# A change to a kernel

A Trainium2 kernel in Tile for eight cores. Each change is traced through the code before it is run; then its result is given, and at the end why.

## The inputs

From the reference program:

~~~python
D_MODEL = 1024
BATCH = 1
SEQ = 256
DEPTH = 2
RET_HEADS = 4
RET_DK = 64
RET_DV = 128
FOX_HEADS = 4
FOX_DH = 64
MEM_HEADS = 4
MEM_DH = 64
MEM_LEN = 256
D_MIX = RET_HEADS * RET_DV + FOX_HEADS * FOX_DH + MEM_HEADS * MEM_DH
RET_CHUNK = 128
Q_BLOCK = 128
D_FF = 2752
N_EXPERTS = 8
TOP_K = 2
ROPE_BASE = 10000.0
EPS = 1e-6
N_DENSE = (DEPTH + 1) // 2
N_MOE = DEPTH // 2
IN_SPLIT = (RET_HEADS * RET_DK, RET_HEADS * RET_DK, RET_HEADS * RET_DV, RET_HEADS * RET_DV,
            FOX_HEADS * FOX_DH, FOX_HEADS * FOX_DH, FOX_HEADS * FOX_DH, FOX_HEADS,
            MEM_HEADS * MEM_DH)
IN_COLS = sum(IN_SPLIT)
kernel_name = "hybrid_retention_fox_memory_moe_trunk"
_drawn_inputs = setup_float32
def setup_float32(seed: int = 0) -> dict:
    key = jax.random.key(0)
    ks = jax.random.split(key, 22)
    f32 = jnp.float32
    def w(k, shape, fan_in):
        return jax.random.normal(k, shape, f32) * (fan_in ** -0.5)
    def gain(k, shape):
        return 1.0 + 0.02 * jax.random.normal(k, shape, f32)
    return {
        "x": jax.random.normal(ks[0], (BATCH, SEQ, D_MODEL), f32),
        "mem": jax.random.normal(ks[1], (BATCH, MEM_LEN, D_MODEL), f32),
        "attn_norm_g": gain(ks[2], (DEPTH, D_MODEL)),
        "w_in": w(ks[3], (DEPTH, D_MODEL, IN_COLS), D_MODEL),
        "forget_bias": jax.random.uniform(ks[4], (DEPTH, FOX_HEADS), f32, minval=1.0, maxval=3.0),
        "fox_q_norm_g": gain(ks[5], (DEPTH, FOX_DH)),
        "fox_k_norm_g": gain(ks[6], (DEPTH, FOX_DH)),
        "mem_q_norm_g": gain(ks[7], (DEPTH, MEM_DH)),
        "mem_k_norm_g": gain(ks[8], (DEPTH, MEM_DH)),
        "mem_norm_g": gain(ks[9], (DEPTH, D_MODEL)),
        "w_mem_kv": w(ks[10], (DEPTH, D_MODEL, 2 * MEM_HEADS * MEM_DH), D_MODEL),
        "out_norm_g": gain(ks[11], (DEPTH, D_MIX)),
        "w_out": w(ks[12], (DEPTH, D_MIX, D_MODEL), D_MIX),
        "ffn_norm_g": gain(ks[13], (DEPTH, D_MODEL)),
        "dense_w_gate": w(ks[14], (N_DENSE, D_MODEL, D_FF), D_MODEL),
        "dense_w_up": w(ks[15], (N_DENSE, D_MODEL, D_FF), D_MODEL),
        "dense_w_down": w(ks[16], (N_DENSE, D_FF, D_MODEL), D_FF),
        "router_w": w(ks[17], (N_MOE, D_MODEL, N_EXPERTS), D_MODEL),
        "expert_w_gate": w(ks[18], (N_MOE, N_EXPERTS, D_MODEL, D_FF), D_MODEL),
        "expert_w_up": w(ks[19], (N_MOE, N_EXPERTS, D_MODEL, D_FF), D_MODEL),
        "expert_w_down": w(ks[20], (N_MOE, N_EXPERTS, D_FF, D_MODEL), D_FF),
    }
def setup_float32(seed=0):
    import zlib
    import numpy as np
    out = dict(_drawn_inputs(seed))
    spreads = {}
    factors = {'fox_k_norm_g': 4.857, 'mem_k_norm_g': 2.827}
    for name, (base, spread) in spreads.items():
        noise = np.random.default_rng([zlib.crc32(name.encode()), seed]).standard_normal(out[name].shape)
        drawn = base * np.exp(spread * noise) if base else spread * noise
        out[name] = __import__('jax').numpy.asarray(drawn.astype(out[name].dtype))
    for name, factor in factors.items():
        out[name] = (out[name] * factor).astype(out[name].dtype)
    return out
def setup_inputs():
    return {k: jnp.asarray(v).astype(jnp.bfloat16) for k, v in setup_float32(0).items()}
~~~

## The kernel

This version passes the check below. Parts that the changes do not touch are left out, as marked.

~~~python
import math
import ml_dtypes
import numpy as np
import concourse.bass as bass
from concourse import mybir
ALL = ("core_a", "core_b", "hbm")
F32 = mybir.dt.float32
F32R = mybir.dt.float32r
BF = mybir.dt.bfloat16
F16 = mybir.dt.float16
U32 = mybir.dt.uint32
I32 = mybir.dt.int32
AF = mybir.ActivationFunctionType
ALU = mybir.AluOpType
AX = mybir.AxisListType
ENG = mybir.EngineType
EPS = 1e-6
P = 128
DFF = 2752
FS = DFF // 8
def input_shard_spec():
    return {
        "w_out": (None, None, ALL),
        "dense_w_gate": (None, None, ALL),
        "dense_w_up": (None, None, ALL),
        "dense_w_down": (None, ALL, None),
        "expert_w_gate": (None, ALL, None, None),
        "expert_w_up": (None, ALL, None, None),
        "expert_w_down": (None, ALL, None, None),
    }
# ... lines 31 to 34 left out
    half = 32
# ... lines 36 to 44 left out
        for blk in range(2):
# ... lines 46 to 51 left out
def kernel(tc, ins, outs):
    nc = tc.nc
    pe, act, dve, pool, sp_ = nc.tensor, nc.scalar, nc.vector, nc.gpsimd, nc.sync
    bt_d, rp_d = [nc.inline_tensor(t, name=f"tab{i}") for i, t in enumerate(_tables())]
    with tc.sbuf_pool(name="w", bufs=1) as wp, tc.sbuf_pool(name="s", bufs=1) as sp, \
            tc.sbuf_pool(name="t", bufs=2) as tp, \
# ... lines 58 to 64 left out
        def U(shape, dt=BF, off=None):
            uid[0] += 1
            n = int(np.prod(shape[1:])) * (4 if dt in (F32, F32R) else 2)
            o = uoff[0] if off is None else off
            if off is None:
                uoff[0] += (n + 31) // 32 * 32
            return up.tile(shape, dt, name=f"u{uid[0]}", offset=o)
        def enter(name, off=0):
            scope[0] = name
            cnt[0] = 0
            aoff[0] = off
        def W(shape, dt=BF):
            uid[0] += 1
            return wp.tile(shape, dt, name=f"w{uid[0]}")
        def S(shape, dt=F32, off=None):
            cnt[0] += 1
            if scope[0] == "g":
                return sp.tile(shape, dt, name=f"{scope[0]}{cnt[0]}")
            n = int(np.prod(shape[1:])) * (2 if dt in (BF, F16) else 4)
            o = aoff[0] if off is None else off
            if off is None:
                aoff[0] += (n + 31) // 32 * 32
            return ap.tile(shape, dt, name=f"{scope[0]}{cnt[0]}", offset=o)
        def T(shape, dt=F32, tag="t", bufs=2):
            return tp.tile(shape, dt, name=tag, bufs=bufs)
        def PS(shape=None, dt=F32):
            return pp.tile(shape or [P, 512], dt, name="ps")
        def mm(out, lhsT, rhs, start=True, stop=True):
            pe.matmul(out, lhsT=lhsT, rhs=rhs, start=start, stop=stop)
        def warm(n):
            f = PS()
            for _ in range(n):
                mm(f[:], ident, zer[:])
        def rsqrt(out, in_, scale, bias):
            act.activation(out, in_, AF.Ln, scale=scale, bias=bias)
            act.activation(out, out, AF.Exp, scale=-0.5)
        def after(later, earlier):
            tc.add_manual_dep(later.ins, earlier.ins.name, mybir.DependencyInfo(mybir.DependencyClass.Sync, mybir.DependencyReason.DATA),
                              reason="bounds the prefetches in flight")
        x = ins["x"]
        uoff[0] = 10272 + 8192
        xrow = U([P, 2, 1024])
        act.dma_start(out=xrow[:], in_=x[0].rearrange("(b p) d -> p b d", p=P))
        iota, pcol = W([P, 256], F16), W([P, 1], F32)
        pool.iota(iota[:], [[-1, 256]], base=-1, channel_multiplier=0, allow_small_or_imprecise_dtypes=True)
        pool.iota(pcol[:], [[0, 1]], base=-1, channel_multiplier=-1, allow_small_or_imprecise_dtypes=True)
        zer = W([P, 512])
        dve.memset(zer[:], 0.0)
        vecA = W([8, P])
        act.dma_start(out=vecA[:], in_=ins["attn_norm_g"][0].rearrange("(k p) -> k p", p=P))
        vec = W([28, P])
        V_MEM, V_A, V_B, V_M = 0, 16, 18, 20
        pool.dma_start(out=vec[V_A:V_A + 2, 0:64], in_=ins["mem_q_norm_g"][:, :])
        pool.dma_start(out=vec[V_A:V_A + 2, 64:128], in_=ins["fox_q_norm_g"][:, :])
        pool.dma_start(out=vec[V_B:V_B + 2, 0:64], in_=ins["mem_k_norm_g"][:, :])
        pool.dma_start(out=vec[V_B:V_B + 2, 64:128], in_=ins["fox_k_norm_g"][:, :])
        pool.dma_start(out=vec[V_MEM:V_MEM + 16, :], in_=ins["mem_norm_g"].rearrange("l (k p) -> (l k) p", p=P))
        pool.dma_start(out=vec[V_M:V_M + 8, :], in_=ins["ffn_norm_g"][1].rearrange("(k p) -> k p", p=P))
        rope_t = W([64, 512], F16)
        act.dma_start(out=rope_t[:], in_=rp_d[:, :])
        pid = nc.partition_id()
        hd = pid // 2
        b128 = (pid % 2) * P
        fbr = W([1, 2])
        bt = W([P, 260])
        pool.dma_start(out=bt[:], in_=bt_d[bass.ds(pid, 1)].rearrange("o p n -> p (o n)"))
        pool.dma_start(out=fbr[:], in_=ins["forget_bias"][:, bass.ds(hd, 1)].rearrange("l o -> o l"))
        act.preload_act_table_set("natural_log_exp_and_others")
        ybr, ybx = S([P, 8, P], F16), S([P, 8, P], F16)
        xbuf = S([P, 8, 256], F16)
        pbuf = [S([8, 256], F32R) for _ in range(2)]
        lbuf = S([P, 8, 18], F32)
        rsbuf = S([P, 8, 256], F16)
        fin = xbuf[:].bitcast(BF).rearrange("p r f -> p (r f)").rearrange("p (h r c) -> p h r c", h=2, r=8)
        shared = [t[:] for t in [ybr, ybx, xbuf, lbuf, rsbuf] + pbuf]
        with tc.collective(replica_groups=[list(range(8))], shared_outs=shared, sems=15) as cc:
            sems = iter(cc.sems)
            def gather(dst, src, pat):
                s = next(sems)
                inc = cc.remote_dma_broadcast_einops(dst, src, remote_sem=s, repeat=pat)
                cc.wait_inc(s, inc, acquire=[dst])
            def a2a(dst, src):
                s = next(sems)
                inc = cc.remote_dma_broadcast_einops(dst, src, remote_sem=s, rearrange="R p S f -> S p R f")
                cc.wait_inc(s, inc, acquire=[dst])
            memrow = U([P, 2, 1024])
            vecL = W([7, P])
            V_FFN, V_ATT1, V_OR, V_OX = 0, 2, 3, 5
            pool.dma_start(out=vecL[V_OX:V_OX + 2, 0:64], in_=ins["out_norm_g"][:, bass.ds(hd * 64 + 512, 64)])
            pool.dma_start(out=vecL[V_OX:V_OX + 2, 64:128], in_=ins["out_norm_g"][:, bass.ds(hd * 64 + 768, 64)])
            pool.dma_start(out=vecL[V_OR:V_OR + 2, :], in_=ins["out_norm_g"][:, bass.ds(hd * P, P)])
            pool.dma_start(out=vecL[V_FFN:V_FFN + 2, :], in_=ins["ffn_norm_g"][:, bass.ds(pid * P, P)])
            pool.dma_start(out=vecL[V_ATT1:V_ATT1 + 1, :], in_=ins["attn_norm_g"][1:2, bass.ds(pid * P, P)])
            decay, cf = bt[:, 0:256].bitcast(F16), bt[:, 256:260].bitcast(F32)
            rw = W([P, 8])
            queue = []
            tick = W([1, 8])
            def ld(dst, src):
                queue.append((dst, src))
            def feed(n, gated=True):
                g = pool.memset(tick[:], 0.0) if gated else None
                for i, (dst, src) in enumerate(queue[:n]):
                    d = sp_.dma_start(out=dst, in_=src)
                    if gated and i == 0:
                        after(d, g)
                del queue[:n]
            def load_win(l, part):
                src = ins["w_in"][l]
                def lw(dst, off, n):
                    return ld(dst, src[:, bass.ds(off, n)].rearrange("(k p) c -> p k c", p=P))
                if part == 0:
                    a = U([P, 8, 320], off=0)
                    lw(a[:, :, 0:64], hd * 64 + 256, 64)
                    lw(a[:, :, 64:128], hd * 64 + 1792, 64)
                    lw(a[:, :, 128:192], hd * 64, 64)
                    lw(a[:, :, 192:256], hd * 64 + 1536, 64)
                    lw(a[:, :, 256:320], hd * 64 + 2308, 64)
                    return a
                if part == 1:
                    v = U([P, 8, 193], off=5120)
                    lw(v[:, :, 192:193], hd + 2304, 1)
                    lw(v[:, :, 0:128], hd * 128 + 512, 128)
                    lw(v[:, :, 128:192], hd * 64 + 2048, 64)
                    return v
                g = U([P, 8, 128], off=8224)
                lw(g[:], hd * 128 + 1024, 128)
                return g
            def load_wmem(l):
                m = W([P, 8, 128])
                src = ins["w_mem_kv"][l]
                for o in range(2):
                    ld(m[:, :, o * 64:o * 64 + 64], src[:, bass.ds(hd * 64 + o * 256, 64)].rearrange("(k p) c -> p k c", p=P))
                return m
            def load_wo(l):
                o = W([P, 8, P])
                ld(o[:, 0:4, :], ins["w_out"][l, 0:512].rearrange("(k p) d -> p k d", p=P))
                for i in range(2):
                    ld(o[i * 64:i * 64 + 64, 4:8, :], ins["w_out"][l, 512 + i * 256:768 + i * 256].rearrange("(k p) d -> p k d", p=64))
                return o
            wqk0 = load_win(0, 0)
            wm0 = load_wmem(0)
# ... lines 206 to 210 left out
            for dst, nm in ((dg, "dense_w_gate"), (du, "dense_w_up")):
                for h in range(2):
                    ld(dst[:, 4 * h:4 * h + 4, :], ins[nm][0, 512 * h:512 * h + 512].rearrange("(k p) f -> p k f", p=P))
            feed(2, False)
            sp_.dma_start(out=memrow[:], in_=ins["mem"][0].rearrange("(b p) d -> p b d", p=P))
            feed(9, False)
            sp_.dma_start(out=rw[:], in_=ins["router_w"][0][bass.ds(pid * P, P)])
            for k in range(3):
                n = min(P, FS - k * P)
                ld(dd[0:n, k, :], ins["dense_w_down"][0, k * P:k * P + n])
            wm1 = load_wmem(1)
            feed(99, False)
# ... lines 223 to 245 left out
            def squares(dst, row):
                for b in range(2):
                    junk = T([P, 1024], BF, tag="junk", bufs=1)
                    act.activation(junk[:], row[:, b, :], AF.Square, accum_out=dst[:, b:b + 1])
# ... lines 250 to 276 left out
            def mem_transposes():
                for k2 in range(2):
                    memp = PS([P, 4, 2, P], BF)
                    for k in range(4):
                        for b in range(2):
                            pe.transpose(memp[:, k, b, :], memrow[:, b, (k2 * 4 + k) * P:(k2 * 4 + k + 1) * P], ident)
                    if k2:
                        act.activation(memT[:, 4:8, :], memp[:].rearrange("p k b t -> p k (b t)"), AF.Copy)
                    else:
                        dve.tensor_copy(memT[:, 0:4, :], memp[:].rearrange("p k b t -> p k (b t)"))
            def squares_mem():
                junk = T([P, 1024], BF, tag="junk", bufs=1)
                act.activation(junk[:], memrow[:, 0, :], AF.Square, accum_out=mssq[:, 0:1])
                junk2 = U([P, 1024], off=10272 + 6144)
                dve.scalar_tensor_tensor(junk2[:], memrow[:, 1, :], 1.0, memrow[:, 1, :], ALU.mult, ALU.mult, accum_out=mssq[:, 1:2])
# ... lines 292 to 294 left out
            def small():
                pr, pv2 = PS(), PS([P, 64], BF)
                for b in range(2):
                    mm(pr[0:1, b * P:(b + 1) * P], ssq[:, b:b + 1], identf[:])
                act.activation(part0[:], pr[0:1, 0:256], AF.Copy)
                pe.transpose(pv2[:, 0:28], vec[:], ident[0:28, 0:28])
                dve.tensor_copy(vc[:], pv2[:, 0:28])
                dve.scalar_tensor_tensor(gg[:], vc[:, V_A:V_A + 2], 0.125, vc[:, V_B:V_B + 2], ALU.mult, ALU.mult)
            mpart = [S([1, 256], F32R)]
            wmg = [U([P, 8, 128], F16, off=10272 + 4096 + 2048 * l) for l in range(2)]
            def mem_gain(l, first):
                g = vc[:, V_MEM + 8 * l:V_MEM + 8 * l + 8].rearrange("p (k o) -> p k o", o=1).to_broadcast([P, 8, 64])
                for h in range(2):
                    (pool if h else first).tensor_tensor(wmg[l][:, :, h * 64:h * 64 + 64], (wm0, wm1)[l][:, :, h * 64:h * 64 + 64], g, ALU.mult)
            def mem_keys(l):
                wm = wmg[l]
                pk = PS()
                for k in range(8):
                    mm(pk[0:64, 0:256], wm[:, k, 0:64], memT[:, k, :], k == 0, k == 7)
                mm(pk[0:P, 256:512], c64[0:1, :], mpart[0][:], True, False)
                sq = T([64, 256], BF, tag="msq", bufs=1)
                act.activation(sq[:], pk[0:64, 0:256], AF.Square)
                return pk, sq
            def mem_values(l, pk, sq):
                wm = wmg[l]
                pvv = PS([P, 2, 64])
                for b in range(2):
                    for k in range(8):
                        mm(pvv[:, b, :], memT[:, k, b * P:(b + 1) * P], wm[:, k, 64:128], k == 0, k == 7)
                mm(pk[:, 256:512], onesb[0:64, :], sq[:], False, True)
                return pk, pvv
            def mem_finish(pk, pvv):
                f = T([64, 256], F32, tag="mf", bufs=1)
                rsqrt(f[:], pk[0:64, 256:512], 1.0 / 64, epsc[0:64, 1:2])
                mk, mv = W([64, 256], F16), W([P, 2, 64], F16)
                dve.tensor_tensor(mk[:], pk[0:64, 0:256], f[:], ALU.mult)
                for b in range(2):
                    dve.tensor_scalar(mv[:, b, :], pvv[:, b, :], rmem[:, b:b + 1], None, ALU.mult)
                return mk, mv
            def attention(l, xg, part, K, wqk, wv, wg, mem=None):
# ... lines 335 to 337 left out
                R = S([P, 132])
# ... lines 339 to 354 left out
                def forget():
                    for b in range(2):
                        for k in range(8):
                            mm(pz[:, b:b + 1], xg[:, k, b * P:(b + 1) * P], wv[:, k, 192:193], k == 0, k == 7)
# ... lines 359 to 371 left out
                else:
# ... lines 373 to 380 left out
                    mm(pfb[:, 0:2], onesf[0:1, :], fbf[:])
                def rope(ps, n, first):
                    t1, t2 = S([64, n]), S([64, n])
                    c, s = [rope_t[:, o:o + 256] if n == 256 else rope_t[:, bass.ds(b128 + o, n)] for o in (0, 256)]
                    dve.tensor_tensor(t1[:], ps[0:64, 0:n], c, ALU.mult)
                    dve.tensor_tensor(t2[0:32, :], ps[32:64, 0:n], s[32:64, :], ALU.mult)
                    dve.tensor_tensor(t2[32:64, :], ps[0:32, 0:n], s[0:32, :], ALU.mult)
                    out = S([64, n], F16)
                    pool.tensor_tensor(out[:], t1[:], t2[:], ALU.add)
                    return out
# ... lines 391 to 405 left out
                def values():
                    for b in range(2):
                        for k in range(8):
                            mm(pvv2[:, b, 0:192], xg[:, k, b * P:(b + 1) * P], wv[:, k, 0:192], k == 0, k == 7)
# ... lines 410 to 426 left out
                def decayed():
                    for b in range(2):
                        dve.scalar_tensor_tensor(pret[:, b * P:(b + 1) * P], pR[:, b * P:(b + 1) * P], rcol[b], decay[:, b * P:(b + 1) * P], ALU.mult, ALU.mult)
# ... lines 430 to 439 left out
                def scaled():
                    for b in range(2):
                        act.activation(vs[:, b, :], pvv2[:, b, 0:192], AF.Copy, scale=rcol[b])
# ... lines 443 to 447 left out
                def fox():
                    for i in range(2):
                        mm(pS[:, 0:256], lfh[:, i, 0:1].to_broadcast([P, P]), tri[:], False, False)
                        mm(pS[:, 128:256], lfh[:, i, 1:2].to_broadcast([P, P]), tri[:, 0:128], False, False)
                    mm(pS[:, 0:256], fqT[64:128, :], fkT[64:128, :], False, True)
# ... lines 453 to 456 left out
                def top(i, ps):
                    dve.tensor_reduce(nm[:, i:i + 1], ps[:, 0:256], AX.X, ALU.max, negate=True)
                    act.activation(prb[:, i, :], ps[:, 0:256], AF.Exp, bias=nm[:, i:i + 1])
                def weighted(i):
                    pT = PS([P, 2, P], F16)
                    for b in range(2):
                        pe.transpose(pT[:, b, :], prb[:, i, b * P:(b + 1) * P], identh[:])
                    dve.tensor_copy(prT[:, 2 * i:2 * i + 2, :], pT[:])
                    o = slice(64 * i, 64 * i + 64)
                    for b in range(2):
                        mm(px[o, 0:128], mv[:, b, :] if i else vs[:, b, 128:192], prT[:, 2 * i + b, :], b == 0, b == 1)
                    for b in range(2):
                        mm(pc[o, 0:128], onesb[:, 0:64], prT[:, 2 * i + b, :], b == 0, b == 1)
                order = (0, 1) if l == 0 else (1, 0)
                pg = PS()
                def gate():
                    for k in range(8):
                        mm(pg[:, 0:128], wg[:, k, :], xg[:, k, qs], k == 0, k == 7)
# ... lines 475 to 522 left out
            def out_proj(wo, xres, zero=(), hot=0):
# ... lines 524 to 534 left out
                return pss
            def push_x(i, pss, gcol):
                enter("px", 24576)
                xg, sq = S([P, 256], F16), S([P, 256], BF)
# ... lines 539 to 549 left out
                for b in range(2):
                    act.activation(xn[:, b * P:(b + 1) * P], pss[b][:, 0:128], AF.Copy)
                return xn
            attention(0, xg0, part0, 1, wqk0, wv0, wg0)
            wqk1 = load_win(1, 0)
            wv1 = load_win(1, 1)
            wg1 = load_win(1, 2)
            cols = [(512 * c, 512 if c < 4 else 704) for c in range(5)]
            eg, eu = [[W([P, 8, 512 if c < 4 else 768]) for c in range(5)] for _ in range(2)]
            for c, (o, w) in enumerate(cols):
                for k in range(0, 8, 2):
                    for dst, nm in ((eg, "expert_w_gate"), (eu, "expert_w_up")):
                        ld(dst[c][:, k:k + 2, 0:w], ins[nm][0, 0, k * P:(k + 2) * P, o:o + w].rearrange("(k p) f -> p k f", p=P))
            feed(3)
            xres = push_x(0, out_proj(wo0, xres, hot=4), vl[:, V_FFN:V_FFN + 1])
            feed(13)
            mem_gain(1, pool)
            warm(5)
            for dst in (eg, eu):
                pool.memset(dst[4][:, :, 704:768], 0.0)
            enter("ffn")
            aT = [S([P, 256], F16) for _ in range(3)]
            m8 = S([P, 8, 256], F16)
            R = S([P, 256])
            for t in range(3):
                n = min(P, FS - t * P)
                pg, pu = PS(), PS()
                for ps, w in ((pg, dg), (pu, du)):
                    for k in range(8):
                        mm(ps[0:n, 0:256], w[:, k, t * P:t * P + n], xbuf[:, k, :], k == 0, k == 7)
                    if t == 0 and ps is pg:
                        pr = PS()
                        mm(pr[:, 0:256], c1[:], pbuf[0][:])
# ... lines 583 to 587 left out
                dve.tensor_tensor(u1[0:n], pu[0:n, 0:256], R[0:n], ALU.mult)
                dve.tensor_tensor(aT[t][0:n, :], g1[0:n], u1[0:n], ALU.mult)
            act.preload_act_table_set("natural_log_exp_and_others")
            groups = [(0, 1), (2, 3), (4, 5), (6,), (7,)]
            pds = {}
            def dense_down(g, ts):
                if g not in pds:
                    pds[g] = PS([P, len(groups[g]), 256])
                for t in ts:
                    n = min(P, FS - t * P)
                    for j, m in enumerate(groups[g]):
                        mm(pds[g][:, j, :], dd[0:n, t, m * P:(m + 1) * P], aT[t][0:n, :], t == 0 and j == 0, t == 2 and m == groups[g][-1])
                if ts[-1] == 2:
                    m, e = groups[g][0], groups[g][-1] + 1
                    if g % 2:
                        dve.tensor_copy(m8[:, m:e, :], pds[g][:])
                    else:
                        act.activation(m8[:, m:e, :], pds[g][:], AF.Copy)
            dense_down(0, (0, 1))
            dense_down(1, (0, 1))
            dense_down(0, (2,))
            dense_down(1, (2,))
            for g in (2, 3, 4):
                dense_down(g, (0, 1, 2))
            a2a(rsbuf[:], m8[:])
            feed(4)
            pss = [PS(), PS()]
            for b in range(2):
                mm(pss[b][:, 0:128], identf[:], xres[:, b * P:(b + 1) * P], True, False)
            mk1 = mem_finish(*mem_values(1, *mem_keys(1)))
            warm(1)
            for b in range(2):
                for r in range(8):
                    mm(pss[b][:, 0:128], ident, rsbuf[:, r, b * P:(b + 1) * P], False, r == 7)
            xres = push_x(1, pss, vl[:, V_ATT1:V_ATT1 + 1])
            feed(17)
            warm(4)
            attention(1, xbuf, pbuf[1], 8, wqk1, wv1, wg1, mk1)
            ed = [[None] * 22 for _ in range(2)]
            for h in range(2):
                for i in range(22):
                    t = (i + 6) % 22
                    e = U([P, 512], off=t * 2048 + h * 1024)
                    n = min(P, DFF - t * P)
                    if t == 21:
                        pool.memset(e[64:128, :], 0.0)
                    ld(e[0:n, :], ins["expert_w_down"][0, 0, t * P:t * P + n, h * 512:h * 512 + 512])
                    ed[h][t] = e[:]
            feed(4)
            enter("l1")
            rwg = W([P, 8], F32)
            dve.tensor_scalar(rwg[:], rw[:], vl[:, V_FFN + 1:V_FFN + 2], None, ALU.mult)
            pidc = W([P, 1], F32)
            dve.tensor_copy(pidc[:], cf[:, 0:1])
            gu = [PS([P, 2, 256]) for _ in range(4)]
            prs = [PS([P, P]) for _ in range(2)]
            for b in range(2):
                mm(prs[b][:], xres[:, b * P:(b + 1) * P], identf[:], True, False)
            pts = out_proj(wo1, xres, gu)
            xT, sqT = S([P, 256]), S([P, 256], BF)
            for b in range(2):
                bs = slice(b * P, (b + 1) * P)
                dve.tensor_copy(xT[:, bs], pts[b][:, 0:128])
                act.activation(sqT[:, bs], xT[:, bs], AF.Square)
            def rows1(b):
                for i, yb in enumerate((ybr, ybx)):
                    for h in range(4):
                        mm(prs[b][:], yb[:, 2 * h + b, :], wo1[:, 4 * i + h, :], False, i == 1 and h == 3)
            lp = S([P, 2, 9])
            xr = S([P, 2, P], F16)
            rows1(0)
            pl = PS([P, 2, 9])
            for b in range(2):
                mm(pl[:, b, 0:8], xT[:, b * P:(b + 1) * P], rwg[:])
            for b in range(2):
                mm(pl[:, b, 8:9], sqT[:, b * P:(b + 1) * P], onesb[:, 0:1])
            act.activation(xr[:, 0, :], prs[0][:], AF.Copy)
            dve.tensor_copy(lp[:], pl[:])
            gather(lbuf[:], lp[:].rearrange("p b f -> p (b f)"), "R p f -> S p R f")
            rows1(1)
            act.activation(xr[:, 1, :], prs[1][:], AF.Copy)
            gather(xbuf[:], xr[:].rearrange("p b d -> p (b d)"), "R p f -> S p R f")
            feed(len(queue))
            warm(3)
            enter("mo")
            yT = [S([P, 2, 256], F16) for _ in range(4)]
            for y in yT:
                pool.memset(y[:], 0.0)
            xall = xbuf[:].rearrange("p r (b d) -> p r b d", b=2)
            ls = S([P, 2, 9])
            dve.tensor_reduce(ls[:].rearrange("p b f -> p (b f)"), lbuf[:].rearrange("p r f -> p f r"), AX.X, ALU.add)
            rr = S([P, 2])
            rsqrt(rr[:], ls[:, :, 8], 1.0 / 1024, epsc[:, 0:1])
            act.preload_act_table_set("silu_and_others")
            mx = S([P, 2, 8])
            ix = S([P, 2, 8], U32)
            for b in range(2):
                dve.max_with_indices(mx[:, b, :], ix[:, b, :], ls[:, b, 0:8])
            eq = S([P, 2, 2])
            dve.tensor_scalar(eq[:], ix[:, :, 0:2], pidc[:], None, ALU.is_equal)
            sel = S([P, 2], F16)
            dve.tensor_tensor(sel[:], eq[:, :, 0], eq[:, :, 1], ALU.add)
            rs = S([P, 2])
            dve.tensor_tensor(rs[:], sel[:], rr[:], ALU.mult)
            pc = PS([P, 4])
            mm(pc[:, 2:3], tri[:, P:256], sel[:, 0:1], True, False)
            mm(pc[:, 2:3], tri[:, P:256], sel[:, 1:2], False, True)
            mm(pc[:, 0:1], tri[:, 0:P], sel[:, 0:1])
            mm(pc[:, 1:2], tri[:, P:256], sel[:, 0:1], True, False)
            mm(pc[:, 1:2], tri[:, 0:P], sel[:, 1:2], False, True)
            warm(2)
            ne = S([P, 1], mybir.dt.int32)
            dve.tensor_scalar(ne[:], pc[:, 2:3], -1.0, 1.0, ALU.mult, ALU.max)
            regs = {}
            def load_n(eng):
                n = eng.value_load(ne[0:1, 0:1], min_val=1, max_val=256)
                regs[eng] = [eng.shape_register(i) for i in range(3)]
                eng.move_shape(regs[eng][0:1], [[(1, n)]])
                return n
            def load_more(eng):
                n = eng.value_load(ne2[0:1, 0:1], min_val=1, max_val=128)
                if eng is pe:
                    eng.move_shape(regs[eng][1:2], [[(1, n)]])
                else:
                    eng.move_shape(regs[eng][1:2], [[(1, n), (P, 2)]])
                    eng.move_shape(regs[eng][2:3], [[(1, nv[eng]), (256, 2)]])
            nv = {e: load_n(e) for e in (pe, act)}
            def dyn(eng, a, i=0):
                return a.shape_from_register(regs[eng][i])
            pos = S([P, 3])
            dve.tensor_copy(pos[:], pc[:, 0:3])
            Pr = S([P, 2, 256], BF)
            for b in range(2):
                dve.tensor_scalar(Pr[:, b, :], iota[:], pos[:, b:b + 1], rs[:, b:b + 1], ALU.is_equal, ALU.mult)
            nv[dve] = load_n(dve)
            def copy(eng, out, in_, scale=None):
                if eng is act:
                    act.activation(out, in_, AF.Copy, scale=1.0 if scale is None else scale)
                elif scale is None:
                    dve.tensor_copy(out, in_)
                else:
                    dve.tensor_scalar(out, in_, scale, None, ALU.mult)
            hgo = aoff[0]
            hg = [S([P, 256], BF) for _ in range(8)]
            for k in range(8):
                ph = PS()
                for b in range(2):
                    mm(dyn(pe, ph[:, 0:256]), xall[:, k, b, :], dyn(pe, Pr[:, b, :]), b == 0, b == 1)
                eng = dve if k % 2 else act
                copy(eng, dyn(eng, hg[k][:]), dyn(eng, ph[:, 0:256]), gM[:, k:k + 1])
            ne1, ne2 = S([P, 1]), S([P, 1], mybir.dt.int32)
            dve.tensor_scalar(ne1[:], pos[:, 2:3], -128.5, 127.0, ALU.is_lt, ALU.mult)
            dve.tensor_scalar(ne2[:], ne1[:], 1.0, None, ALU.add)
            aT = [S([P, 2, 256], BF) for _ in range(11)]
            PwT = S([P, 2, 256], F16)
            xout = W([P, 2, P], F16)
            xf = xbuf[:].rearrange("p r f -> p (r f)")
            for t2 in range(11):
                pg, pu = gu[t2 % 2], gu[2 + t2 % 2]
                for j in range(2):
                    t = t2 * 2 + j
                    c = min(t // 4, 4)
                    for ps, w in ((pg, eg[c]), (pu, eu[c])):
                        for k in range(8):
                            mm(dyn(pe, ps[:, j, :]), w[:, k, (t - 4 * c) * P:(t - 4 * c + 1) * P], dyn(pe, hg[k][:]), k == 0, k == 7)
                s1 = T([P, 2, 256], F16, tag="s2")
                act.activation(s1[:], pg[:], AF.Silu)
                dve.tensor_tensor(aT[t2][:], s1[:], pu[:], ALU.mult)
                if t2 == 1:
                    dl = S([P, 2])
                    dve.tensor_tensor(dl[:], mx[:, :, 1], mx[:, :, 0], ALU.subtract)
                    dve.tensor_tensor(dl[:], dl[:], rr[:], ALU.mult)
                    wt = S([P, 2, 2])
                    act.activation(dl[:], dl[:], AF.Tanh, scale=0.5)
                if t2 == 2:
                    dve.tensor_scalar(wt[:, :, 0], dl[:], -0.5, 0.5, ALU.mult, ALU.add)
                    dve.tensor_scalar(wt[:, :, 1], dl[:], 0.5, 0.5, ALU.mult, ALU.add)
                    dve.tensor_tensor(wt[:], wt[:], eq[:], ALU.mult)
                    wc = S([P, 2])
                    dve.tensor_tensor(wc[:], wt[:, :, 0], wt[:, :, 1], ALU.add)
                    Pw = S([P, 2, 256], F16)
                    for b in range(2):
                        dve.tensor_scalar(Pw[:, b, :], iota[:], pos[:, b:b + 1], wc[:, b:b + 1], ALU.is_equal, ALU.mult)
                    for h in range(2):
                        dve.tensor_copy(xout[:, h, :], xf[:, bass.ds(h * 1024 + (pid % 4) * 256 + (pid // 4) * P, P)])
                if t2 == 6:
                    for eng in (pe, act, dve):
                        load_more(eng)
                if t2 == 4:
                    pw = PS([P, 2, 256], F16)
                    for sb in range(2):
                        for b in range(2):
                            pe.transpose(pw[:, sb, b * P:(b + 1) * P], Pw[:, b, sb * P:(sb + 1) * P], identh[:])
                    act.activation(PwT[:], pw[:], AF.Copy)
            m8 = [S([P, 2, 4, P], F16, off=hgo + 2048 * h) for h in range(2)]
            half = [rsbuf[:, 4 * h:4 * h + 4, :].rearrange("p a (b d) -> p (a b) d", b=2) for h in range(2)]
            pd = {}
            def down(h, ts):
                for i, t in ts:
                    for q in range(2):
                        if i == 0:
                            pd[2 * h + q] = PS([P, 2, 256])
                        for j in range(2):
                            m = 2 * q + j
                            mm(dyn(pe, pd[2 * h + q][:, j, :]), ed[h][t][:, m * P:(m + 1) * P], dyn(pe, aT[t // 2][:, t % 2, :]),
                               i == 0 and j == 0, i == 21 and j == 1)
            def rows(u, e0):
                copy(e0, dyn(e0, yT[u][:], 2), dyn(e0, pd[u][:], 2))
                pT, pU = PS([P, 2, P], F16), PS([P, 2, P])
                for i in range(2):
                    pe.transpose(pT[:, i, :], yT[u][:, i, 0:P], identh[:])
                for i in range(2):
                    mm(dyn(pe, pU[:, i, :], 1), yT[u][:, i, P:256], dyn(pe, ident, 1), i == 0, i == 1)
                y0, y1 = S([P, 2, P], BF), S([P, 2, P], BF)
                copy(e0, y0[:], pT[:])
                copy(e0, dyn(e0, y1[:], 1), dyn(e0, pU[:], 1))
                return y0, y1
            def scatter(u, ys, e0):
                y0, y1 = ys
                po = PS([P, 2, 2, P])
                for b in range(2):
                    mm(po[:, b].rearrange("p n d -> p (n d)"), PwT[:, 0, b * P:(b + 1) * P], y0[:].rearrange("p n d -> p (n d)"), True, False)
                    for i in range(2):
                        mm(dyn(pe, po[:, b, i, :], 1), PwT[:, 1, b * P:(b + 1) * P], dyn(pe, y1[:, i, :], 1), False, i == 1)
                copy(e0, m8[u // 2][:, :, 2 * (u % 2):2 * (u % 2) + 2, :], po[:])
            first = list(enumerate([(i + 6) % 20 for i in range(20)] + [20, 21]))
            second = list(enumerate((i + 6) % 22 for i in range(22)))
            down(0, first)
            down(1, second[:4])
            ys = [rows(0, act), rows(1, dve)]
            down(1, second[4:12])
            scatter(0, ys[0], act)
            scatter(1, ys[1], dve)
            a2a(half[0], m8[0][:].rearrange("p b q d -> p (b q) d"))
            down(1, second[12:])
            ys = [rows(2, act), rows(3, dve)]
            scatter(2, ys[0], act)
            scatter(3, ys[1], dve)
            pss = [PS([P, P]) for _ in range(2)]
            for h in range(2):
                mm(pss[h][:], identh[:], xout[:, h, :], True, False)
            fo = [S([P, P], BF) for _ in range(2)]
            s1, f0, f1 = [next(sems) for _ in range(3)]
            i1 = cc.remote_dma_broadcast_einops(half[1], m8[1][:].rearrange("p b q d -> p (b q) d"), remote_sem=s1, rearrange="R p S f -> S p R f")
            for r in range(8):
                mm(pss[0][:], identh[:], half[0][:, r, :], False, r == 7)
            dve.tensor_copy(fo[0][:], pss[0][:])
            j0 = cc.remote_dma_broadcast_einops(fin[:, 0], fo[0][:], remote_sem=f0, repeat="R p f -> S p R f")
            cc.wait_inc(s1, i1, acquire=[half[1]])
            rest_ = S([P, P], F16)
            dve.tensor_tensor(rest_[:], half[1][:, 6, :], half[1][:, 7, :], ALU.add)
            for r in range(6):
                mm(pss[1][:], identh[:], half[1][:, r, :], False, r == 5)
            dve.tensor_tensor(fo[1][:], pss[1][:], rest_[:], ALU.add)
            j1 = cc.remote_dma_broadcast_einops(fin[:, 1], fo[1][:], remote_sem=f1, repeat="R p f -> S p R f")
            cc.wait_inc(f0, j0, acquire=[fin[:, 0]])
            cc.wait_inc(f1, j1, acquire=[fin[:, 1]])
            for h in range(2):
                eng = act if h else nc.sync
                eng.dma_start(out=outs[0][0, :, h * 512:(h + 1) * 512].rearrange("(b p) d -> p b d", p=P),
                              in_=fin[:, h].rearrange("p (b q) c -> p b (q c)", b=2))
~~~

## The check

Each version is built for the chip and then run in the instruction-level simulator with its race detector on. The run must end, and the outputs must be finite and agree with the reference within bounds. A version can fail by a data race, a semaphore race, a deadlock, NaN or inf, wrong values, a read of memory that it has not written, or a refusal by the build. The simulator fills memory that was never written with NaN and refuses most reads of bytes that still belong to an earlier tile. Tile gives a tile its slot at its first write; tiles of one tag take their slots in the order in which the code first writes them, while other ready work may be reordered; a deadlock over slots is found when the kernel is built.

## Change 1, to the kernel above

~~~diff
--- before.py
+++ after.py
@@ -135,7 +135,11 @@
         pbuf = [S([8, 256], F32R) for _ in range(2)]
         lbuf = S([P, 8, 18], F32)
         rsbuf = S([P, 8, 256], F16)
-        fin = xbuf[:].bitcast(BF).rearrange("p r f -> p (r f)").rearrange("p (h r c) -> p h r c", h=2, r=8)
+        dcol, qc = (768, 256), (192, 64)
+        def parts(t):
+            f = t.rearrange("p r f -> p (r f)")
+            return f[:, 0:1536].rearrange("p (r c) -> p r c", r=8), f[:, 1536:2048].rearrange("p (r c) -> p r c", r=8)
+        fin = parts(xbuf[:].bitcast(BF))
         shared = [t[:] for t in [ybr, ybx, xbuf, lbuf, rsbuf] + pbuf]
         with tc.collective(replica_groups=[list(range(8))], shared_outs=shared, sems=15) as cc:
             sems = iter(cc.sems)
@@ -624,16 +628,28 @@
             warm(4)
             attention(1, xbuf, pbuf[1], 8, wqk1, wv1, wg1, mk1)
             ed = [[None] * 22 for _ in range(2)]
-            for h in range(2):
-                for i in range(22):
-                    t = (i + 6) % 22
-                    e = U([P, 512], off=t * 2048 + h * 1024)
-                    n = min(P, DFF - t * P)
-                    if t == 21:
-                        pool.memset(e[64:128, :], 0.0)
-                    ld(e[0:n, :], ins["expert_w_down"][0, 0, t * P:t * P + n, h * 512:h * 512 + 512])
-                    ed[h][t] = e[:]
-            feed(4)
+            src = ins["expert_w_down"][0, 0]
+            for i in range(22):
+                t = (i + 7) % 22
+                e = U([P, 768], off=t * 1536)
+                n = min(P, DFF - t * P)
+                if t == 21:
+                    pool.memset(e[64:128, :], 0.0)
+                ld(e[0:n, :], src[t * P:t * P + n, 0:768])
+                ed[0][t] = e[:]
+            for i in range(11):
+                t = (2 * i + 6) % 22
+                e = U([P, 2, 256], off=33792 + t * 512)
+                if t == 20:
+                    pool.memset(e[64:128, 1, :], 0.0)
+                    for k in range(2):
+                        n = min(P, DFF - (t + k) * P)
+                        ld(e[0:n, k, :], src[(t + k) * P:(t + k) * P + n, 768:1024])
+                else:
+                    ld(e[:], src[t * P:(t + 2) * P, 768:1024].rearrange("(k p) d -> p k d", p=P))
+                for k in range(2):
+                    ed[1][t + k] = e[:, k, :]
+            feed(3)
             enter("l1")
             rwg = W([P, 8], F32)
             dve.tensor_scalar(rwg[:], rw[:], vl[:, V_FFN + 1:V_FFN + 2], None, ALU.mult)
@@ -668,7 +684,7 @@
             act.activation(xr[:, 1, :], prs[1][:], AF.Copy)
             gather(xbuf[:], xr[:].rearrange("p b d -> p (b d)"), "R p f -> S p R f")
             feed(len(queue))
-            warm(3)
+            warm(10)
             enter("mo")
             yT = [S([P, 2, 256], F16) for _ in range(4)]
             for y in yT:
@@ -695,7 +711,7 @@
             mm(pc[:, 0:1], tri[:, 0:P], sel[:, 0:1])
             mm(pc[:, 1:2], tri[:, P:256], sel[:, 0:1], True, False)
             mm(pc[:, 1:2], tri[:, 0:P], sel[:, 1:2], False, True)
-            warm(2)
+            warm(4)
             ne = S([P, 1], mybir.dt.int32)
             dve.tensor_scalar(ne[:], pc[:, 2:3], -1.0, 1.0, ALU.mult, ALU.max)
             regs = {}
@@ -705,10 +721,12 @@
                 eng.move_shape(regs[eng][0:1], [[(1, n)]])
                 return n
             def load_more(eng):
-                n = eng.value_load(ne2[0:1, 0:1], min_val=1, max_val=128)
                 if eng is pe:
-                    eng.move_shape(regs[eng][1:2], [[(1, n)]])
+                    v = eng.value_load(new[0:1, 0:1], min_val=2, max_val=1025)
+                    eng.move_shape(regs[eng][1:2], [[(1, (v % 2) * 127 + 1)]])
+                    eng.move_shape(regs[eng][2:3], [[(1, v // 2)]])
                 else:
+                    n = eng.value_load(ne2[0:1, 0:1], min_val=1, max_val=128)
                     eng.move_shape(regs[eng][1:2], [[(1, n), (P, 2)]])
                     eng.move_shape(regs[eng][2:3], [[(1, nv[eng]), (256, 2)]])
             nv = {e: load_n(e) for e in (pe, act)}
@@ -738,9 +756,15 @@
             ne1, ne2 = S([P, 1]), S([P, 1], mybir.dt.int32)
             dve.tensor_scalar(ne1[:], pos[:, 2:3], -128.5, 127.0, ALU.is_lt, ALU.mult)
             dve.tensor_scalar(ne2[:], ne1[:], 1.0, None, ALU.add)
+            nw, new = S([P, 1]), S([P, 1], mybir.dt.int32)
+            dve.tensor_scalar(nw[:], pos[:, 2:3], 6.0, 600.0, ALU.mult, ALU.add)
+            dve.tensor_scalar(nw[:], nw[:], 512.0, 1.0, ALU.min, ALU.max)
+            nf = S([P, 1])
+            dve.tensor_scalar(nf[:], pos[:, 2:3], -128.5, None, ALU.is_lt)
+            dve.scalar_tensor_tensor(new[:], nw[:], 2.0, nf[:], ALU.mult, ALU.add)
             aT = [S([P, 2, 256], BF) for _ in range(11)]
             PwT = S([P, 2, 256], F16)
-            xout = W([P, 2, P], F16)
+            xout = W([P, 256], F16)
             xf = xbuf[:].rearrange("p r f -> p (r f)")
             for t2 in range(11):
                 pg, pu = gu[t2 % 2], gu[2 + t2 % 2]
@@ -768,8 +792,9 @@
                     Pw = S([P, 2, 256], F16)
                     for b in range(2):
                         dve.tensor_scalar(Pw[:, b, :], iota[:], pos[:, b:b + 1], wc[:, b:b + 1], ALU.is_equal, ALU.mult)
-                    for h in range(2):
-                        dve.tensor_copy(xout[:, h, :], xf[:, bass.ds(h * 1024 + (pid % 4) * 256 + (pid // 4) * P, P)])
+                    for e in range(4):
+                        blk = (pid % 4) * 3 + e if e < 3 else (pid % 4) + 12
+                        pool.tensor_copy(xout[:, e * 64:e * 64 + 64], xf[:, bass.ds((blk // 2) * 256 + (blk % 2) * 64 + (pid // 4) * P, 64)])
                 if t2 == 6:
                     for eng in (pe, act, dve):
                         load_more(eng)
@@ -779,20 +804,30 @@
                         for b in range(2):
                             pe.transpose(pw[:, sb, b * P:(b + 1) * P], Pw[:, b, sb * P:(sb + 1) * P], identh[:])
                     act.activation(PwT[:], pw[:], AF.Copy)
-            m8 = [S([P, 2, 4, P], F16, off=hgo + 2048 * h) for h in range(2)]
-            half = [rsbuf[:, 4 * h:4 * h + 4, :].rearrange("p a (b d) -> p (a b) d", b=2) for h in range(2)]
+            m8 = [S([P, 2, n], F16, off=hgo + o) for n, o in zip(dcol, (0, 3072))]
+            half = parts(rsbuf[:])
             pd = {}
             def down(h, ts):
                 for i, t in ts:
-                    for q in range(2):
-                        if i == 0:
-                            pd[2 * h + q] = PS([P, 2, 256])
+                    for u in ((0, 1, 2), (3,))[h]:
+                        if u not in pd:
+                            pd[u] = PS([P, 2, 256])
                         for j in range(2):
-                            m = 2 * q + j
-                            mm(dyn(pe, pd[2 * h + q][:, j, :]), ed[h][t][:, m * P:(m + 1) * P], dyn(pe, aT[t // 2][:, t % 2, :]),
+                            m = 2 * (u % 3) + j
+                            mm(dyn(pe, pd[u][:, j, :]), ed[h][t][:, m * P:(m + 1) * P], dyn(pe, aT[t // 2][:, t % 2, :]),
                                i == 0 and j == 0, i == 21 and j == 1)
-            def rows(u, e0):
-                copy(e0, dyn(e0, yT[u][:], 2), dyn(e0, pd[u][:], 2))
+                    if h == 0 and 17 <= i < 21:
+                        if 3 not in pd:
+                            pd[3] = PS([P, 2, 256])
+                        mm(dyn(pe, pd[3][:].rearrange("p j n -> p (j n)")[0:128], 2), zer[:, 0:128], dyn(pe, zer[:], 2))
+            def send(h, s):
+                return cc.remote_dma_broadcast_einops(half[h], m8[h][:].rearrange("p b (q d) -> p (b q) d", q=4), remote_sem=s, rearrange="R p S f -> S p R f")
+            def rows(u, e0, e1):
+                if e0 is e1:
+                    copy(e0, dyn(e0, yT[u][:], 2), dyn(e0, pd[u][:], 2))
+                else:
+                    for i, e in enumerate((e0, e1)):
+                        copy(e, dyn(e, yT[u][:, i, :]), dyn(e, pd[u][:, i, :]))
                 pT, pU = PS([P, 2, P], F16), PS([P, 2, P])
                 for i in range(2):
                     pe.transpose(pT[:, i, :], yT[u][:, i, 0:P], identh[:])
@@ -800,49 +835,76 @@
                     mm(dyn(pe, pU[:, i, :], 1), yT[u][:, i, P:256], dyn(pe, ident, 1), i == 0, i == 1)
                 y0, y1 = S([P, 2, P], BF), S([P, 2, P], BF)
                 copy(e0, y0[:], pT[:])
-                copy(e0, dyn(e0, y1[:], 1), dyn(e0, pU[:], 1))
+                copy(e1, dyn(e1, y1[:], 1), dyn(e1, pU[:], 1))
                 return y0, y1
-            def scatter(u, ys, e0):
+            def scatter(u, ys, es):
                 y0, y1 = ys
-                po = PS([P, 2, 2, P])
-                for b in range(2):
-                    mm(po[:, b].rearrange("p n d -> p (n d)"), PwT[:, 0, b * P:(b + 1) * P], y0[:].rearrange("p n d -> p (n d)"), True, False)
+                po = [PS([P, 2, P]), PS([P, 2, P])] if u > 1 else [PS([P, 2, 2, P])]
+                pb = [po[0][:], po[1][:]] if u > 1 else [po[0][:, b] for b in range(2)]
+                o = m8[u // 3][:, :, 256 * (u % 3):256 * (u % 3) + 256]
+                for b in range(2):
+                    mm(pb[b].rearrange("p n d -> p (n d)"), PwT[:, 0, b * P:(b + 1) * P], y0[:].rearrange("p n d -> p (n d)"), True, False)
                     for i in range(2):
-                        mm(dyn(pe, po[:, b, i, :], 1), PwT[:, 1, b * P:(b + 1) * P], dyn(pe, y1[:, i, :], 1), False, i == 1)
-                copy(e0, m8[u // 2][:, :, 2 * (u % 2):2 * (u % 2) + 2, :], po[:])
-            first = list(enumerate([(i + 6) % 20 for i in range(20)] + [20, 21]))
+                        mm(dyn(pe, pb[b][:, i, :], 1), PwT[:, 1, b * P:(b + 1) * P], dyn(pe, y1[:, i, :], 1), False, i == 1)
+                    if u > 1:
+                        copy(es[b], o[:, b, :], pb[b].rearrange("p n d -> p (n d)"))
+                if u < 2:
+                    copy(es, o, po[0][:].rearrange("p b n d -> p b (n d)"))
+            def last(u):
+                es = (act, dve)
+                for i, e in enumerate(es):
+                    copy(e, dyn(e, yT[u][:, i, :]), dyn(e, pd[u][:, i, :]))
+                pT, pU = [PS([P, P], F16) for _ in es], PS([P, 2, P])
+                for i in range(2):
+                    pe.transpose(pT[i][:], yT[u][:, i, 0:P], identh[:])
+                for i in range(2):
+                    mm(dyn(pe, pU[:, i, :], 1), yT[u][:, i, P:256], dyn(pe, ident, 1), i == 0, i == 1)
+                y0, y1 = [S([P, P], BF) for _ in es], S([P, 2, P], BF)
+                for i, e in enumerate(es):
+                    copy(e, y0[i][:], pT[i][:])
+                copy(act, dyn(act, y1[:], 1), dyn(act, pU[:], 1))
+                po = [PS([P, 2, P]) for _ in es]
+                for i in range(2):
+                    for b in range(2):
+                        mm(po[i][:, b, :], PwT[:, 0, b * P:(b + 1) * P], y0[i][:], b == 0, False)
+                for i, e in enumerate(es):
+                    for b in range(2):
+                        mm(dyn(pe, po[i][:, b, :], 1), PwT[:, 1, b * P:(b + 1) * P], dyn(pe, y1[:, i, :], 1), False, b == 1)
+                    copy(e, m8[1][:, :, i * P:(i + 1) * P], po[i][:])
+            first = list(enumerate([(i + 7) % 20 for i in range(20)] + [20, 21]))
             second = list(enumerate((i + 6) % 22 for i in range(22)))
             down(0, first)
             down(1, second[:4])
-            ys = [rows(0, act), rows(1, dve)]
-            down(1, second[4:12])
+            ys = [rows(0, act, act), rows(1, dve, dve)]
+            down(1, second[4:6])
+            ys.append(rows(2, act, dve))
             scatter(0, ys[0], act)
             scatter(1, ys[1], dve)
-            a2a(half[0], m8[0][:].rearrange("p b q d -> p (b q) d"))
-            down(1, second[12:])
-            ys = [rows(2, act), rows(3, dve)]
-            scatter(2, ys[0], act)
-            scatter(3, ys[1], dve)
-            pss = [PS([P, P]) for _ in range(2)]
+            down(1, second[6:10])
+            scatter(2, ys[2], (act, dve))
+            s0, s1, f0, f1 = [next(sems) for _ in range(4)]
+            cc.wait_inc(s0, send(0, s0), acquire=[half[0]])
+            down(1, second[10:])
+            last(3)
+            pss = [PS([P, n]) for n in qc]
             for h in range(2):
-                mm(pss[h][:], identh[:], xout[:, h, :], True, False)
-            fo = [S([P, P], BF) for _ in range(2)]
-            s1, f0, f1 = [next(sems) for _ in range(3)]
-            i1 = cc.remote_dma_broadcast_einops(half[1], m8[1][:].rearrange("p b q d -> p (b q) d"), remote_sem=s1, rearrange="R p S f -> S p R f")
+                mm(pss[h][:], identh[:], xout[:, h * 192:h * 192 + qc[h]], True, False)
+            fo = [S([P, n], BF) for n in qc]
+            i1 = send(1, s1)
             for r in range(8):
                 mm(pss[0][:], identh[:], half[0][:, r, :], False, r == 7)
             dve.tensor_copy(fo[0][:], pss[0][:])
-            j0 = cc.remote_dma_broadcast_einops(fin[:, 0], fo[0][:], remote_sem=f0, repeat="R p f -> S p R f")
+            j0 = cc.remote_dma_broadcast_einops(fin[0], fo[0][:], remote_sem=f0, repeat="R p f -> S p R f")
             cc.wait_inc(s1, i1, acquire=[half[1]])
-            rest_ = S([P, P], F16)
+            rest_ = S([P, 64], F16)
             dve.tensor_tensor(rest_[:], half[1][:, 6, :], half[1][:, 7, :], ALU.add)
             for r in range(6):
                 mm(pss[1][:], identh[:], half[1][:, r, :], False, r == 5)
             dve.tensor_tensor(fo[1][:], pss[1][:], rest_[:], ALU.add)
-            j1 = cc.remote_dma_broadcast_einops(fin[:, 1], fo[1][:], remote_sem=f1, repeat="R p f -> S p R f")
-            cc.wait_inc(f0, j0, acquire=[fin[:, 0]])
-            cc.wait_inc(f1, j1, acquire=[fin[:, 1]])
+            j1 = cc.remote_dma_broadcast_einops(fin[1], fo[1][:], remote_sem=f1, repeat="R p f -> S p R f")
+            cc.wait_inc(f0, j0, acquire=[fin[0]])
+            cc.wait_inc(f1, j1, acquire=[fin[1]])
             for h in range(2):
                 eng = act if h else nc.sync
-                eng.dma_start(out=outs[0][0, :, h * 512:(h + 1) * 512].rearrange("(b p) d -> p b d", p=P),
-                              in_=fin[:, h].rearrange("p (b q) c -> p b (q c)", b=2))
+                eng.dma_start(out=outs[0][0, :, h * 768:h * 768 + dcol[h]].rearrange("(b p) d -> p b d", p=P),
+                              in_=fin[h].rearrange("p (b q) c -> p b (q c)", b=2))
~~~

### Trace

1. The diff, in order.
- `parts`, `dcol`, `qc`, `fin`: xbuf (as BF) is viewed as 8×192 and 8×64 columns instead of two halves of 8×128.
- `ed`: the down weights become 22 tiles [P,768] and 11 tiles [P,2,256] in the U region; `feed(4)` becomes `feed(3)`.
- `warm(3)` becomes `warm(10)` and `warm(2)` becomes `warm(4)`; each takes one "ps" tile.
- `load_more`: PE reads `new` and sets shape registers 1 and 2.
- `nw`, `nf`, `new`: new S tiles. `xout` becomes [P,256].
- The `xout` copies move from DVE to Pool, as four 64-column pieces.
- `m8`, `half`: 768/256 split over the hg bytes and over rsbuf.
- `down`, `send`, `rows`, `scatter`, `last`: PSUM tiles pd[0..3], dummy matmuls into pd[3], two-engine evacuation.
- The tail: semaphores s0, s1, f0, f1; pss, fo, rest_ and the output DMAs are resized.

2. Views. `f[:, 0:1536]` with r=8 gives c=192, and `f[:, 1536:2048]` gives c=64; 1536+512=2048 is the row of both xbuf and rsbuf. `fin[0].rearrange("p (b q) c -> p b (q c)", b=2)` gives [P,2,768], matching output columns 0:768. `fin[1]` gives [P,2,256], matching 768:1024.

3. Weight tiles, in bytes. [P,768] BF is 1536 B, so 22 tiles end at 33792. The [P,2,256] tiles are 1024 B at 33792+512t for even t; t=20 starts at 44032 and ends at 45056. The old end was 22·2048=45056, so there is no growth. First trip: t=7, 10752 to 12288. Middle trip: i=14, t=21, 32256 to 33792, n=64, with `pool.memset(e[64:128, :], 0.0)` covering the rest. Last trip: t=6, 9216 to 10752. That one overlaps wg1 (8224 to 10272), which is why it comes last; the overlap makes it wait for attention(1)'s reads, which are earlier in the code. In the second loop t runs 6, 8, ..., 20, 0, 2, 4; t=20 loads k=0 with n=128 and k=1 with n=64, and rows 64:128 of k=1 are memset. Every byte read as lhsT is written. `feed(len(queue))` issues whatever `feed(3)` left. Could the in-order SP queue block on a reader that needs a later load? All readers of the old U tiles stand earlier and use loads queued earlier, so no cycle forms.

4. Shape values. `ne` is computed as max(-pc, 1), so pos[:,2] is minus the count. nw = 600-6·count, clamped to 1..512; nf is 1 for count above 128; new = 2·nw+nf. Count 0: 1024. Count 64: nw=216, new=432. Count 130: nw=1, new=3. The range is within the declared 2..1025. `(v % 2) * 127 + 1` is 1 or 128, equal to ne2, so PE and the copying engines agree on register 1. `v // 2` is at most 512, the width of `zer` and of the flattened pd[3]. Small integers convert to I32 exactly. Register 2 on PE was not used before, and `load_more` runs at t2==6, ahead of any use in `down`.

5. Dummy matmuls. At h==0, i=17..20, pd[3] is created if absent and written with start=True from zeros; `zer` was fully memset. Do these leave something that pollutes the real sum? down(1) at i==0, j==0 uses start=True. The Trainium skill's PSUM page says that this clears the written bits of the whole bank over the quadrants written, so j==0 overwrites, and j==1 with start=False finds clear bits and overwrites too. The zeros drop out.

6. `down` indices. u=0,1,2 give m=0..5, columns 0..768. u=3 gives u%3=0, m=0,1, within the 256-column ed[1]. `first` runs t=7..19, 0..6, 20, 21; `second` runs 6..21, 0..5. Each covers 22 tiles once, with the stop at i==21.

7. PSUM slots. The pool declaration is left out; eight banks exist. While gu's four tiles finish, pd[0..2] and pd[3] take four more. Then pT and pU of rows 0 and 1 can take gu's four. rows(2) needs two: rows 0's copies on ACT and rows 1's on DVE release theirs without needing anything of rows(2). The scatters use 1, 1 and 2. `last` uses two pT, one pU and two po beside pd[3], then pss two. pd[3] frees after the yT[3] copies, and no consumer sits behind its own allocation. The suspected slot deadlock has no cycle.

8. Two engines on one bank. rows(2) and last(3) copy pd[u][:,0] on ACT and pd[u][:,1] on DVE, out of one bank. On the chip, concurrent reads would collide; Tile serializes same-bank accesses of two engines within a tensor, so they are ordered. In scatter(2) po[0] and po[1] are separate tiles and hence separate banks, as are the two pT and two po of `last`.

9. `scatter` and `last` arithmetic. For u<2 one bank holds both b; b=1's start clears bits only after b=0's group has finished on PE, so the data stay. In `last`, po[i] starts only at b==0; b==1 lands on clear bits. The PwT[:,1] product then adds n columns. With n=1 the one y1 column is zero, since yT is zero past the count. Destinations: m8[0] columns 256·u for u=0..2, m8[1] columns 0:128 and 128:256. Every m8 byte is written before `send`. m8[0] is 3072 B and m8[1] is 1024 B, filling exactly hg's 8·512=4096 B; hg's readers precede.

10. Exchange. `send` views m8[0] as (b q)=8 blocks of 192: core s gets token block s//4, columns (s%4)·192. m8[1]: columns 768+(s%4)·64. The residual must match: blk=(pid%4)·3+e, offset (blk//2)·256+(blk%2)·64+(pid//4)·128. pid=0, e=0: 0. pid=5, e=2: blk 5, 512+64+128=704, which is D column 2·128+64=320=192+128, right. pid=7, e=3: blk 15, 1792+64+128=1984, ending at 2048, inside xf. `xout[:, 192:256]` feeds pss[1].

11. The Pool copy of xbuf. fin aliases xbuf, and peers overwrite it with j0. Before, DVE read xbuf before its aT products, hence before m8[0]. Now Pool reads it. A peer's j0 needs this core's send(0), whose data do not depend on `xout`; the pss matmul that reads `xout` comes after send(0). What orders them? Copies are written at t2==2, long before send(0). The issuing queue of `remote_dma_broadcast_einops` is not printed. The gates `pool.memset(tick[:])` placed directly after the exchanges suggest it is Pool; then the copies precede the trigger in Pool's program. The Trainium skill warns that Pool order is no barrier between Q7 cores, so completion is not proven by that alone. The copies depend only on the gathered xbuf and run while nine more t2 trips and all of down(0) remain. A race is not established by the printed lines, but this edge is the thinnest one.

12. Operands of that copy: SBUF to SBUF F16 on Pool, no PSUM, and pid is already used in Pool DMAs. Legal.

13. Semaphores and space. Before, the tail took one in a2a and three more; now four, the same. `wait_inc(s0, ...)` precedes the reads of half[0], s1's those of half[1], and f0 and f1 guard the output DMAs. S space: +96 B for nw, new and nf, against -128 B for rest_; y tiles and fo total the same. No growth.

14. Weighing. Column maps, PSUM flags, shape bounds, slots and bytes all close. The riskiest access is the Pool read of xf against the peers' write into `fin[0]`; the line that bears on it is `cc.wait_inc(s0, send(0, s0), acquire=[half[0]])`, since no peer sends j0 before this core's send(0), which stands well after the copies. The forecast is a pass, with a data race as the main alternative.

Verdict before the run: it passes the check (chance of passing: 75 in 100).

### Result

The version failed with a data race.

~~~text
concourse.bass_interp.WorkerRaceCondition: Worker process crashed during simulation: 1 (exit code 1), 2 (exit code 1), 3 (exit code 1), 4 (exit code 1), 5 (exit code 1), 6 (exit code 1)
Worker 1 raised bass_rust.RaceCondition: Multi-core race on g3_147: prior op issued by core 0, current op issued by core 1 (detected on core 0)
WRITE(g3_147) without proper synchronization with prior op READ(g3_147) which is core 0 Pool instruction #50, but this WRITE is only synchronized with core 0 Pool instructions through #46.
Prior Instruction I-1527 :  PL TensorCopy out=[dt.float16@w96_1406_set+128:[[256, 128], [1, 64]]] in=[dt.float16@g3_147_set:R[Pool_tmp_3954][[2048, 128], [1, 64]]]  update:S[Pool_88]+=3 layer=timed_kernel
Current Instruction I-2175 :  PL RemoteDMABroadcastHostgenTriggerAnt wait:S[DVE_88]>=157 out=[dt.bfloat16@g3_147_set:[[2048, 128], [1, 1536]]] in=[dt.bfloat16@mo55_2163_set:[[192, 128], [1, 192]]] contiguous_bytes=384 remote_sem=114 remote_sem_name=collective_13_88 local_sem_update=SyncUpdate(sync_type='semaphore', id=138, ant_name='DMAHOSTGEN2_88', update_mode='sem-add-imm', update_value=16, update_reg=None) src_stride_d=0 src_stride_i=262144 src_stride_j=0 dst_stride_s=384 dst_stride_i=262144 dst_stride_j=0 dim_i=128 dim_j=1 dst_shared=False cce=0 cce_dtype=0 replica_group_size=8 port_peer_o [cut]
Prior Instruction Traceback:
File "kernel.py", line 797, in kernel
pool.tensor_copy(xout[:, e * 64:e * 64 + 64], xf[:, bass.ds((blk // 2) * 256 + (blk % 2) * 64 + (pid // 4) * P, 64)])
Current Instruction Traceback:
File "kernel.py", line 897, in kernel
j0 = cc.remote_dma_broadcast_einops(fin[0], fo[0][:], remote_sem=f0, repeat="R p f -> S p R f")
~~~

## Trying a fix

Step 11 names this fault and lets it pass. The message sets core 0's Pool #50, a `pool.tensor_copy` from `xf` into `xout`, against core 1's `j0` write into `fin[0]` over the same `g3_147`; that write is ordered behind core 0's Pool only through #46. Code order before `send(0, s0)` supplies no completion. A repair can put all four copies' completion ahead of m8[0]; `PwT` feeds every scatter.

~~~diff
--- before.py
+++ after.py
@@ -793,7 +793,8 @@
                     for b in range(2):
                         dve.tensor_scalar(Pw[:, b, :], iota[:], pos[:, b:b + 1], wc[:, b:b + 1], ALU.is_equal, ALU.mult)
+                    xc = []
                     for e in range(4):
                         blk = (pid % 4) * 3 + e if e < 3 else (pid % 4) + 12
-                        pool.tensor_copy(xout[:, e * 64:e * 64 + 64], xf[:, bass.ds((blk // 2) * 256 + (blk % 2) * 64 + (pid // 4) * P, 64)])
+                        xc.append(pool.tensor_copy(xout[:, e * 64:e * 64 + 64], xf[:, bass.ds((blk // 2) * 256 + (blk % 2) * 64 + (pid // 4) * P, 64)]))
                 if t2 == 6:
                     for eng in (pe, act, dve):
@@ -804,5 +805,7 @@
                         for b in range(2):
                             pe.transpose(pw[:, sb, b * P:(b + 1) * P], Pw[:, b, sb * P:(sb + 1) * P], identh[:])
-                    act.activation(PwT[:], pw[:], AF.Copy)
+                    pwc = act.activation(PwT[:], pw[:], AF.Copy)
+                    for c in xc:
+                        after(pwc, c)
             m8 = [S([P, 2, n], F16, off=hgo + o) for n, o in zip(dcol, (0, 3072))]
             half = parts(rsbuf[:])
~~~

The `PwT` write now waits for the four Pool copies. The scatter matmuls read `PwT`, their results fill `m8[0]`, `send(0, s0)` reads that, and a peer's `j0` needs the data sent, so the read is ordered before the overwrite. The copies need only the gathered xbuf, so no cycle forms, and no tile is added. The risks are a later fault in the tail that the abort hid, and `after` used on an ACT instruction; a pass is likely. Chance of passing: 83 in 100.

The patched version passed the check.

The run confirms that the race is gone and that no later fault was hidden; the patched version was not run on a chip. The patch cures the fault: ACT's `PwT` write really waits for all four Pool copies. It gives up ACT's freedom to run ahead of Pool there. Moving the copies back to DVE is another place to mend, at the cost of that part of the change.

## Why change 1 failed

The rule, from the message, is that a peer's write needs proof that the earlier read completed; the reader's place in Pool's program alone does not count. In the passing kernel DVE made these copies ahead of its own copy into m8[0], on which the a2a waited.

On a chip the copies would be long finished before a peer's answer to send(0) could arrive, so only the checker objects.

The trace in hindsight. Step 11 went wrong. It picked out the right read and write and then dismissed them: "A race is not established by the printed lines". It relied on program order and elapsed work ("nine more t2 trips and all of down(0) remain"), although it had just stated that Pool order does not prove completion. The needed test was to list the readers of `xout` and Pool's later compute instructions: the only reader is `mm(pss[h][:], identh[:], xout[...])`, after send(0), and Pool computes nothing between the copies and send(0), so nothing that send(0) waits for had waited for Pool's copies. Step 11 itself says that the matmul comes later, and together with the absence of any later Pool compute instruction before send(0) that should have closed the question as a race. Its count is also off: after t2==2, trips 3 to 10 remain, which is eight. It also says that DVE used to read xbuf "before its aT products", but those copies stood after the products of trips 0 to 2; what ordered them was DVE's later copy into m8[0].

Step 14 then cited `cc.wait_inc(s0, send(0, s0), acquire=[half[0]])` as the protection. The `wait_inc` in it executes nothing by itself and makes this core's later accesses to half[0] wait for the count; the send in it waits for the writers of m8[0]. Neither says anything of the Pool reads of xbuf, and standing "well after the copies" in the code is not an ordering.

To carry over. When a read of a buffer that peers later overwrite moves to another engine, check that the send which lets the peers proceed depends on that read's completion, through a consumer of its result, a later instruction of the same in-order engine on which the send waits (as DVE's copy into m8[0] was), or an explicit dependency. The engine's program order alone and the distance in the code are no substitute under this check.
